# ScalarE pass loop of the MoE phase: order of the final-norm square root, the kept rows and the buffer waits in the extra passes

A Trainium2 kernel in raw Bass, reviewed for correctness before it was run.

## The reference

~~~python
import jax, jax.numpy as jnp
from jax import lax
import numpy as np
D_MODEL = 1024
BATCH = 1
SEQ = 512
DEPTH = 1
RWKV_HEADS = 8
RWKV_HEAD_DIM = 64
RWKV_WIDTH = RWKV_HEADS * RWKV_HEAD_DIM
DECAY_LORA = 32
ICLR_LORA = 32
VRES_LORA = 32
GATE_LORA = 96
SGU_GROUPS = 4
SGU_WIDTH = 256
SGU_CHUNK = 128
CONV_WIDTH = 256
CONV_KERNEL = 31
N_BRANCHES = 3
OFF_R = 0
OFF_K = OFF_R + RWKV_WIDTH
OFF_V = OFF_K + RWKV_WIDTH
OFF_WL = OFF_V + RWKV_WIDTH
OFF_AL = OFF_WL + DECAY_LORA
OFF_GL = OFF_AL + ICLR_LORA
RWKV_COLS = OFF_GL + GATE_LORA
OFF_SGU = RWKV_COLS
OFF_CONV = OFF_SGU + 2 * SGU_WIDTH
OFF_GATE = OFF_CONV + 2 * CONV_WIDTH
IN_COLS = OFF_GATE + N_BRANCHES * D_MODEL
OFF_VRES = IN_COLS
N_EXPERTS = 32
N_GROUPS = 4
EXPERTS_PER_GROUP = N_EXPERTS // N_GROUPS
TOP_K = 2
D_EXPERT = 512
EXPERT_BLOCK = 256
ALPHA = (2 * DEPTH) ** 0.25
BETA = (8 * DEPTH) ** -0.25
LN_EPS = 1e-5
GN_EPS = 64e-5
kernel_name = 'hybrid_rwkv7_sgu_conformer_grouped_moe'
def layer_norm(x, g, b):
    xf = x.astype(jnp.float32)
    mu = jnp.mean(xf, axis=-1, keepdims=True)
    var = jnp.mean(jnp.square(xf - mu), axis=-1, keepdims=True)
    return ((xf - mu) * lax.rsqrt(var + LN_EPS)).astype(x.dtype) * g + b
def token_shift_mix(p, mu):
    prev = jnp.pad(p, ((0, 0), (1, 0), (0, 0)))[:, :-1]
    return p + (prev - p) * mu
def wkv7_scan(r, decay, k, v, a, b):
    bsz, _, h, n = r.shape
    def step(state, inp):
        r_t, w_t, k_t, v_t, a_t, b_t = inp
        sa = jnp.einsum('bhvk,bhk->bhv', state, a_t)
        state = (state * w_t[:, :, None, :] + sa[..., None] * b_t[:, :, None, :]
                 + v_t[..., None] * k_t[:, :, None, :])
        return state, jnp.einsum('bhvk,bhk->bhv', state, r_t)
    xs = tuple(jnp.moveaxis(t, 1, 0) for t in (r, decay, k, v, a, b))
    _, y = lax.scan(step, jnp.zeros((bsz, h, n, n), jnp.float32), xs)
    return jnp.moveaxis(y, 0, 1)
def rwkv7_branch(r, k, v, wl, al, gl, w0, w_up, a0, a_up, g_up, k_k, k_a, r_k, gn_g, gn_b, w_o):
    f32 = jnp.float32
    bsz, seq, _ = r.shape
    def heads(t):
        return t.astype(f32).reshape(bsz, seq, RWKV_HEADS, RWKV_HEAD_DIM)
    w_log = -jax.nn.softplus(-(w0 + jnp.tanh(wl) @ w_up)) - 0.5
    decay = jnp.exp(-jnp.exp(heads(w_log)))
    iclr = jax.nn.sigmoid(a0 + al @ a_up)
    gate = jax.nn.sigmoid(gl) @ g_up
    kk = heads(k * k_k)
    kk = kk / jnp.maximum(jnp.sqrt(jnp.sum(kk * kk, axis=-1, keepdims=True)), 1e-12)
    kh = heads(k * (1 + (iclr - 1) * k_a))
    rh, vh, ah = heads(r), heads(v), heads(iclr)
    y = wkv7_scan(rh, decay, kh, vh, -kk, kk * ah)
    mu = jnp.mean(y, axis=-1, keepdims=True)
    var = jnp.mean(jnp.square(y - mu), axis=-1, keepdims=True)
    hn = (RWKV_HEADS, RWKV_HEAD_DIM)
    yn = (y - mu) * lax.rsqrt(var + GN_EPS) * gn_g.astype(f32).reshape(hn) + gn_b.astype(f32).reshape(hn)
    bonus = jnp.sum(rh * kh * r_k.astype(f32), axis=-1, keepdims=True) * vh
    out = (yn + bonus).reshape(bsz, seq, RWKV_WIDTH).astype(r.dtype) * gate
    return out @ w_o
def sgu_branch(pb, ln_g, ln_b, w_s, b_s, w_o):
    z = jax.nn.gelu(pb, approximate=False)
    u, v = z[..., :SGU_WIDTH], z[..., SGU_WIDTH:]
    v = layer_norm(v, ln_g, ln_b)
    bsz, seq, _ = v.shape
    vg = v.reshape(bsz, seq // SGU_CHUNK, SGU_CHUNK, SGU_GROUPS, SGU_WIDTH // SGU_GROUPS)
    causal = jnp.tril(jnp.ones((SGU_CHUNK, SGU_CHUNK), dtype=bool))
    w_c = jnp.where(causal, w_s, 0)
    mixed = jnp.einsum('gpq,bcqgd->bcpgd', w_c, vg) + jnp.transpose(b_s)[:, :, None]
    return (u * mixed.reshape(bsz, seq, SGU_WIDTH)) @ w_o
def conv_branch(pc, dw_kernel, dw_bias, ln_g, ln_b, w_o):
    h = pc[..., :CONV_WIDTH] * jax.nn.sigmoid(pc[..., CONV_WIDTH:])
    h = lax.conv_general_dilated(
        h, dw_kernel[:, None, :], window_strides=(1,), padding=[(CONV_KERNEL - 1, 0)],
        dimension_numbers=('NWC', 'WIO', 'NWC'), feature_group_count=CONV_WIDTH) + dw_bias
    h = jax.nn.silu(layer_norm(h, ln_g, ln_b))
    return h @ w_o
def grouped_moe(x, router_w, router_b, w_gate, w_up, w_down):
    bsz, seq, d = x.shape
    t = bsz * seq
    xf = x.reshape(t, d)
    scores = jax.nn.sigmoid((xf @ router_w).astype(jnp.float32))
    sel = (scores + router_b.astype(jnp.float32)).reshape(t, N_GROUPS, EXPERTS_PER_GROUP)
    group_score = jnp.sum(lax.top_k(sel, TOP_K)[0], axis=-1)
    grp = jnp.argmax(group_score, axis=-1)
    sel_in = jnp.take_along_axis(sel, grp[:, None, None], axis=1)[:, 0]
    _, local = lax.top_k(sel_in, TOP_K)
    expert = grp[:, None] * EXPERTS_PER_GROUP + local
    gate = jnp.take_along_axis(scores, expert, axis=1)
    gate = gate / jnp.sum(gate, axis=-1, keepdims=True)
    tk = t * TOP_K
    flat_e = expert.reshape(tk)
    flat_tok = jnp.repeat(jnp.arange(t, dtype=jnp.int32), TOP_K)
    flat_g = gate.reshape(tk)
    order = jnp.argsort(flat_e)
    e_sorted = flat_e[order]
    counts = jnp.bincount(flat_e, length=N_EXPERTS)
    padded = (counts + EXPERT_BLOCK - 1) // EXPERT_BLOCK * EXPERT_BLOCK
    pad_end = jnp.cumsum(padded)
    pad_start = pad_end - padded
    start = jnp.cumsum(counts) - counts
    dest = pad_start[e_sorted] + jnp.arange(tk, dtype=jnp.int32) - start[e_sorted]
    n_blocks = (tk + EXPERT_BLOCK - 1) // EXPERT_BLOCK + N_EXPERTS
    rows = n_blocks * EXPERT_BLOCK
    buf_tok = jnp.full((rows,), t, jnp.int32).at[dest].set(flat_tok[order])
    buf_gate = jnp.zeros((rows,), jnp.float32).at[dest].set(flat_g[order])
    block_expert = jnp.clip(
        jnp.searchsorted(pad_end, jnp.arange(n_blocks, dtype=jnp.int32) * EXPERT_BLOCK, side='right'),
        0, N_EXPERTS - 1)
    xb = jnp.take(xf, buf_tok, axis=0, mode='fill', fill_value=0).reshape(n_blocks, EXPERT_BLOCK, d)
    def expert_block(args):
        xblk, e = args
        h = jax.nn.silu(xblk @ w_gate[e]) * (xblk @ w_up[e])
        return h @ w_down[e]
    yb = lax.map(expert_block, (xb, block_expert)).reshape(rows, d)
    y = jnp.zeros((t, d), yb.dtype).at[buf_tok].add(yb * buf_gate[:, None].astype(yb.dtype), mode='drop')
    return y.reshape(bsz, seq, d)
def setup_inputs(seed: int = 0) -> dict:
    key = jax.random.key(seed)
    ks = iter(jax.random.split(key, 48))
    def nrm(shape, scale):
        return jax.random.normal(next(ks), shape, jnp.float32) * scale
    def uni(shape, lo, hi):
        return jax.random.uniform(next(ks), shape, jnp.float32, lo, hi)
    d, L = D_MODEL, DEPTH
    return {
        'x': nrm((BATCH, SEQ, d), 1.0),
        'w_in_first': nrm((d, IN_COLS), d ** -0.5),
        'w_in_rest': nrm((L - 1, d, IN_COLS + VRES_LORA), d ** -0.5),
        'rwkv_mu': uni((L, RWKV_COLS), 0.0, 1.0),
        'rwkv_mu_vres': uni((L - 1, VRES_LORA), 0.0, 1.0),
        'rwkv_w0': uni((L, RWKV_WIDTH), -5.0, 0.0),
        'rwkv_w_up': nrm((L, DECAY_LORA, RWKV_WIDTH), 0.5 * DECAY_LORA ** -0.5),
        'rwkv_a0': nrm((L, RWKV_WIDTH), 0.5),
        'rwkv_a_up': nrm((L, ICLR_LORA, RWKV_WIDTH), 0.5 * ICLR_LORA ** -0.5),
        'rwkv_g_up': nrm((L, GATE_LORA, RWKV_WIDTH), GATE_LORA ** -0.5),
        'rwkv_v0': nrm((L - 1, RWKV_WIDTH), 0.5),
        'rwkv_v_up': nrm((L - 1, VRES_LORA, RWKV_WIDTH), 0.5 * VRES_LORA ** -0.5),
        'rwkv_k_k': 0.85 + nrm((L, RWKV_WIDTH), 0.1),
        'rwkv_k_a': 1.0 + nrm((L, RWKV_WIDTH), 0.1),
        'rwkv_r_k': nrm((L, RWKV_HEADS, RWKV_HEAD_DIM), 0.1),
        'rwkv_gn_g': 1.0 + nrm((L, RWKV_WIDTH), 0.1),
        'rwkv_gn_b': nrm((L, RWKV_WIDTH), 0.01),
        'rwkv_w_o': nrm((L, RWKV_WIDTH, d), BETA * RWKV_WIDTH ** -0.5),
        'sgu_ln_g': 1.0 + nrm((L, SGU_WIDTH), 0.1),
        'sgu_ln_b': nrm((L, SGU_WIDTH), 0.01),
        'sgu_w': nrm((L, SGU_GROUPS, SGU_CHUNK, SGU_CHUNK), SGU_CHUNK ** -0.5),
        'sgu_b': 1.0 + nrm((L, SGU_GROUPS, SGU_CHUNK), 0.1),
        'sgu_w_o': nrm((L, SGU_WIDTH, d), BETA * SGU_WIDTH ** -0.5),
        'conv_dw': nrm((L, CONV_KERNEL, CONV_WIDTH), CONV_KERNEL ** -0.5),
        'conv_db': nrm((L, CONV_WIDTH), 0.01),
        'conv_ln_g': 1.0 + nrm((L, CONV_WIDTH), 0.1),
        'conv_ln_b': nrm((L, CONV_WIDTH), 0.01),
        'conv_w_o': nrm((L, CONV_WIDTH, d), BETA * CONV_WIDTH ** -0.5),
        'w_out': nrm((L, d, d), BETA * d ** -0.5),
        'ln1_g': 1.0 + nrm((L, d), 0.1),
        'ln1_b': nrm((L, d), 0.01),
        'router_w': nrm((d, N_EXPERTS), d ** -0.5),
        'router_b': nrm((N_EXPERTS,), 0.01),
        'moe_w_gate': nrm((L, N_EXPERTS, d, D_EXPERT), d ** -0.5),
        'moe_w_up': nrm((L, N_EXPERTS, d, D_EXPERT), d ** -0.5),
        'moe_w_down': nrm((L, N_EXPERTS, D_EXPERT, d), BETA * D_EXPERT ** -0.5),
        'ln2_g': 1.0 + nrm((L, d), 0.1),
        'ln2_b': nrm((L, d), 0.01),
    }
def reference(x, w_in_first, w_in_rest, rwkv_mu, rwkv_mu_vres, rwkv_w0, rwkv_w_up, rwkv_a0, rwkv_a_up,
              rwkv_g_up, rwkv_v0, rwkv_v_up, rwkv_k_k, rwkv_k_a, rwkv_r_k, rwkv_gn_g, rwkv_gn_b, rwkv_w_o,
              sgu_ln_g, sgu_ln_b, sgu_w, sgu_b, sgu_w_o, conv_dw, conv_db, conv_ln_g, conv_ln_b, conv_w_o,
              w_out, ln1_g, ln1_b, router_w, router_b, moe_w_gate, moe_w_up, moe_w_down, ln2_g, ln2_b):
    v_first = None
    for l in range(DEPTH):
        w_in = w_in_first if l == 0 else w_in_rest[l - 1]
        proj = x @ w_in
        pa = token_shift_mix(proj[..., :RWKV_COLS], rwkv_mu[l])
        r = pa[..., OFF_R:OFF_K]
        k = pa[..., OFF_K:OFF_V]
        v = pa[..., OFF_V:OFF_WL]
        wl = pa[..., OFF_WL:OFF_AL]
        al = pa[..., OFF_AL:OFF_GL]
        gl = pa[..., OFF_GL:RWKV_COLS]
        if l == 0:
            v_first = v
        else:
            vl = token_shift_mix(proj[..., OFF_VRES:], rwkv_mu_vres[l - 1])
            v = v + (v_first - v) * jax.nn.sigmoid(rwkv_v0[l - 1] + vl @ rwkv_v_up[l - 1])
        o_a = rwkv7_branch(r, k, v, wl, al, gl, rwkv_w0[l], rwkv_w_up[l], rwkv_a0[l], rwkv_a_up[l],
                           rwkv_g_up[l], rwkv_k_k[l], rwkv_k_a[l], rwkv_r_k[l], rwkv_gn_g[l], rwkv_gn_b[l],
                           rwkv_w_o[l])
        o_b = sgu_branch(proj[..., OFF_SGU:OFF_CONV], sgu_ln_g[l], sgu_ln_b[l], sgu_w[l], sgu_b[l], sgu_w_o[l])
        o_c = conv_branch(proj[..., OFF_CONV:OFF_GATE], conv_dw[l], conv_db[l], conv_ln_g[l], conv_ln_b[l],
                          conv_w_o[l])
        gates = jax.nn.sigmoid(proj[..., OFF_GATE:IN_COLS])
        merged = (gates[..., :D_MODEL] * o_a + gates[..., D_MODEL:2 * D_MODEL] * o_b
                  + gates[..., 2 * D_MODEL:] * o_c)
        x = layer_norm(ALPHA * x + merged @ w_out[l], ln1_g[l], ln1_b[l])
        moe_out = grouped_moe(x, router_w, router_b, moe_w_gate[l], moe_w_up[l], moe_w_down[l])
        x = layer_norm(ALPHA * x + moe_out, ln2_g[l], ln2_b[l])
    return x
_drawn_inputs = setup_inputs
def setup_inputs(seed=0):
    import zlib
    import numpy as np
    out = dict(_drawn_inputs(seed))
    spreads = {}
    factors = {'rwkv_w_up': 6.498,
     'rwkv_k_k': 3.744,
     'rwkv_gn_g': 2.758,
     'rwkv_gn_b': 24.944,
     'sgu_ln_g': 2.783,
     'sgu_ln_b': 22.682,
     'sgu_b': 2.94,
     'conv_db': 11.387,
     'conv_ln_b': 24.618,
     'ln2_b': 5.462,
     'conv_ln_g': 2.712}
    for name, (base, spread) in spreads.items():
        noise = np.random.default_rng([zlib.crc32(name.encode()), seed]).standard_normal(out[name].shape)
        drawn = base * np.exp(spread * noise) if base else spread * noise
        out[name] = __import__('jax').numpy.asarray(drawn.astype(out[name].dtype))
    for name, factor in factors.items():
        out[name] = (out[name] * factor).astype(out[name].dtype)
    return out
~~~

## The kernel before

This version deadlocked:

~~~text
DeadlockException: Deadlock detected!
simulate(): machine quiescent with 14 timeline(s) still parked — deadlock:
  core 0 I-2443: parked on SemWait { wait: SyncWait { sync_type: semaphore, id: 245, ant_name: Some("deviation"), wait_mode: sem_ge_reg, wait_value: None, wait_reg: Some("DVE_tmp_2440") }, receive_overhead_ns: 7 }
  core 0 I-2445: parked on DeviceAcquire { device: Engine { engine: DVE, component: WAIT_STAGE }, role: OTHER, parts: DeviceParts { mask: 65535, mode: 0 } }
  core 0 I-5617: parked on DeviceAcquire { device: Engine { engine: PE, component: WAIT_STAGE }, role: OTHER, parts: DeviceParts { mask: 65535, mode: 0 } }
  core 0 I-5617: parked on SemWait { wait: SyncWait { sync_type: semaphore, id: 242, ant_name: Some("half_stats"), wait_mode: sem_ge_reg, wait_value: None, wait_reg: Some("PE_tmp_5614") }, receive_overhead_ns: 29 }
  core 0 I-5618: parked on DeviceAcquire { device: Engine { engine: PE, component: WAIT_STAGE }, role: OTHER, parts: DeviceParts { mask: 65535, mode: 0 } }
  core 0 I-5623: parked on DeviceAcquire { device: Engine { engine: PE, component: WAIT_STAGE }, role: OTHER, parts: DeviceParts { mask: 65535, mode: 0 } }
  core 0 I-5631: parked on SemWait { wait: SyncWait { sync_type: semaphore, id: 97, ant_name: Some("barrier_Pool_Activation_PE_DVE_SP_release"), wait_mode: sem_ge_imm, wait_value: Some(1), wait_reg: None }, receive_overhead_ns: 0 }
[cut]
~~~

Parts that the change does not touch are left out, as marked.

~~~python
from contextlib import ExitStack
import numpy as np
import concourse.bass as bass
from concourse import mybir
F32 = mybir.dt.float32
I32 = mybir.dt.int32
U32 = mybir.dt.uint32
ALU = mybir.AluOpType
ACT = mybir.ActivationFunctionType
AX_X = mybir.AxisListType.X
ADD, SUB, MUL, MAX = ALU.add, ALU.subtract, ALU.mult, ALU.max
P = 128
T, D = 512, 1024
KT = D // P
TT = T // P
HD = 64
RW = 512
HP = RW // P
LORA_W, LORA_A, LORA_G = 32, 32, 96
SGU = 256
CONV, TAPS = 256, 31
OFF_WL = 3 * RW
OFF_GL = OFF_WL + LORA_W + LORA_A
OFF_SGU = OFF_GL + LORA_G
OFF_CONV = OFF_SGU + 2 * SGU
OFF_GATE = OFF_CONV + 2 * CONV
ALPHA = 2 ** 0.25
LN_EPS, GN_EPS = 1e-5, 64e-5
DECAY_SCALE = float(np.exp(-0.5))
N_EXP, GROUPS, TOPK, FE = 32, 4, 2, 512
PER_GROUP = N_EXP // GROUPS
SLOTS = 64
MORE = T * TOPK // SLOTS - 1
PASSES = N_EXP + MORE + 1
GU = KT * 2 * FE
WD = FE // P * D
CHUNK = 2 * 2 * FE
NCH = (GU + WD) // CHUNK
BIG = 1e30
MU, W0, A0, KK_, KA_, RK_, GNG, GNB, CDB, CLG, CLB, CDW = 0, 14, 18, 22, 26, 30, 34, 38, 42, 44, 46, 48
N_PAR = CDW + 2 * TAPS
CONSTS = {}
def constant_table():
    i, j = np.arange(P)[:, None], np.arange(P)[None, :]
    same64 = i // 64 == j // 64
    ic, jc = i % HD, np.arange(HD)[None, :]
    blocks = {
        "ident": i == j,
        "ident_twice": (i % 64) == np.arange(64)[None, :],
        "within16": (ic // 16 == jc // 16) & (jc < ic),
        "within16T": (ic // 16 == jc // 16) & (ic < jc),
# ... lines 52 to 58 left out
        "slot_iota": j % SLOTS + 0 * i,
        "iota": np.arange(64)[None, :] + np.zeros((P, 1)),
        "expert_left": N_EXP - np.arange(N_EXP)[None, :] + np.zeros((P, 1)),
        "group_left": GROUPS - np.arange(GROUPS)[None, :] + np.zeros((P, 1)),
        "half_row": 2 * (np.arange(P)[:, None] + P * (np.arange(TOPK * TT) % TT)[None, :]) - 4 * T,
        "multiples": SLOTS * np.arange(1, T // SLOTS)[None, :] + np.zeros((P, 1)),
        "half": np.arange(P)[:, None] // SLOTS,
    }
    at, parts = 0, []
# ... lines 68 to 72 left out
TABLE = constant_table()
FILL = {"prep": 13, "turned": 2, "scores": 5, "solve": 1, "chain": 1, "y": 3, "var": 0}
EARLY_FILL = {"v_norm": 8, "conv_sum": 8, "conv_sq": 4, "conv_norm": 12}
CHUNKS = T // HD
GATE_TILES, EARLY = 3 * D // P, 4
PAIR_GATES = (GATE_TILES - EARLY) // HP
FILL["var"] = PAIR_GATES * KT - sum(v * {"chain": CHUNKS - 1, "solve": 5}.get(k, 1) for k, v in FILL.items())
assert FILL["var"] >= 0 and sum(EARLY_FILL.values()) == EARLY * KT and (GATE_TILES - EARLY) % HP == 0
def column_tiles():
    tiles = [(OFF_CONV + P * i, P) for i in range(4)]
# ... lines 83 to 92 left out
TILES = column_tiles()
RING = 4
V_TILES = (4, 5)
# ... lines 96 to 101 left out
class Gates:
    def __init__(self):
        self.done = 0
    def step(self, n):
        first = self.done
        self.done += n
        return range(first, self.done)
def phase_of_gate(g):
    if g < EARLY:
# ... lines 111 to 113 left out
def program(nc, x_tok, xT, w_in, par, table, lora, rows, sgu_b, sgu_wT, w_o, w_out, router_w, zeros, w_gu, w_down, out):
    with ExitStack() as ctx:
        def sb(name, shape, dt=F32):
            return ctx.enter_context(nc.sbuf_tensor(name, shape, dt))
        def sem(name):
            return ctx.enter_context(nc.semaphore(name))
# ... lines 120 to 130 left out
        ARENA = 23100
# ... lines 132 to 134 left out
        proj = ctx.enter_context(nc.psum_tensor("proj", [P, 2, T], F32))
        bank = ctx.enter_context(nc.psum_tensor("bank", [P, 6, T], F32))
# ... lines 137 to 141 left out
        CLG_S, GNG_S, EPS_CONV, EPS_GN, MU_LATE = N_PAR, N_PAR + 2, N_PAR + 6, N_PAR + 7, N_PAR + 8
        WL, HALF = (slice(0, LORA_W + LORA_A), slice(P // 2, P // 2 + LORA_W + LORA_A)), T // 2
# ... lines 144 to 154 left out
        PADDED = T + TAPS - 1
# ... lines 156 to 177 left out
        KS, VS = (slice(0, HD), slice(HD, P)), (slice(HD, P), slice(0, HD))
# ... lines 179 to 181 left out
        V, AK = (per_chunk(HD) for _ in range(2))
        BR, KR = (per_chunk(P) for _ in range(2))
        L16, L16T, LX, ZT = (per_chunk(HD) for _ in range(4))
        E, ET = (arena[:, at:at + T].rearrange("p (h j n) -> p h j n", h=2, j=TT) for at in (8 * T, 10 * T))
# ... lines 186 to 199 left out
        SETS = 4
# ... lines 201 to 205 left out
        w_chunk = [pieces[NCH * b:NCH * (b + 1)] for b in range(SETS)]
        assert KT * D + KT * T == GU + WD == GATE_TILES * T and N_EXP % SETS == 0 and routing_at == GU + WD + 4 * CHUNK
        cut = Cut(routing_at)
        pass_hot = cut(8 * 3 * PASSES, r="p (n i q) -> p n i q", k=dict(n=8, i=3))
# ... lines 210 to 221 left out
        y_e, y_low = const[:, at:at + T], const[:, at + T:at + 2 * T]
        assert at == P + P // 2 and at + 2 * T <= TABLE.shape[1]
        raw_flat = raw[:, :, :].rearrange("p i n -> p (i n)")
        place = {"late": 0, "raw": 0}
# ... lines 226 to 249 left out
        x1_dram = nc.dram_tensor("x1_rows", (T * 2, D // 2), F32).ap()
        y_dram = nc.dram_tensor("y_rows", (T * 2, D // 2), F32).ap()
# ... lines 252 to 295 left out
        s_xeTp, s_xeT, s_hp, s_silu, s_h, s_hTp, s_hT, s_yp, s_ye, s_yst, s_ylow = map(
            sem, ["xeT_psum", "xeT_out", "h_psum", "silu_ready", "h_ready", "hT_psum", "hT_out", "ye_psum", "ye_ready",
                  "lower_rows_stored", "lower_rows_in"])
        s_stat, s_pair, s_dev, s_root, s_x2 = map(sem, ["half_stats", "pair_stats_psum", "deviation_in", "deviation", "x2_ready"])
        s_base, s_sum, s_gains = sem("lower_rows_summed"), sem("rows_summed"), sem("gains_in_psum")
        s_norm2, s_y0 = sem("last_norm_steps"), sem("lower_rows_zeroed")
# ... lines 302 to 375 left out
        def _(pool):
# ... lines 377 to 422 left out
            def gather(p):
                pool.tensor_copy(idx_now[:, 0:1], idx_tab[:, bass.ds(p, 1)]).then_inc(s_idx, 1)
                pool.wait_ge(s_idx, p + 1)
                pool.sem_inc(s_begun, 1)
                pool.indirect_dma_start(xe, None, x1_dram, bass.IndirectOffsetOnAxis(ap=idx_now[:, 0:1], axis=0),
                                        bounds_check=last_half_row, oob_is_err=False).then_inc(s_xe, 16)
            def next_tokens(p):
# ... lines 430 to 432 left out
                gather(p + 1)
            def lower_rows(p, first=False):
                pool.tensor_copy(up_now[:, 0:1], up_tab[:, bass.ds(p, 1)]).then_inc(s_up, 1)
                pool.wait_ge(s_up, p + 1)
                if not first:
                    pool.wait_ge(s_yst, p * 16)
                pool.sem_inc(s_begun, 1)
                pool.indirect_dma_start(y_low, None, y_dram, bass.IndirectOffsetOnAxis(ap=up_now[:, 0:1], axis=0),
                                        bounds_check=last_half_row, oob_is_err=False).then_inc(s_ylow, 16)
            def scatter_lower(p):
# ... lines 443 to 445 left out
                pool.sem_inc(s_begun, 1)
                pool.indirect_dma_start(y_dram, bass.IndirectOffsetOnAxis(ap=low_now[:, 0:1], axis=0), y_e, None,
                                        bounds_check=last_half_row, oob_is_err=False).then_inc(s_yst, 16)
            def scatter_out(p, first=False):
                if not first:
                    pool.wait_ge(s_ost, p * 16)
                pool.tensor_copy(out_now[:, 0:1], up_tab[:, bass.ds(p, 1)]).then_inc(s_outidx, 1)
                pool.wait_ge(s_outidx, p + 1)
                pool.wait_ge(s_x2, p + 1)
                pool.sem_inc(s_begun, 1)
                pool.indirect_dma_start(out_dram, bass.IndirectOffsetOnAxis(ap=out_now[:, 0:1], axis=0), x2, None,
                                        bounds_check=last_half_row, oob_is_err=False).then_inc(s_ost, 16)
            def one_pass(p, first=False):
                next_tokens(p + 1)
                scatter_lower(p)
                pool.wait_ge(s_ylow, p * 16 + 16)
                pool.wait_ge(s_base, p + 2)
                lower_rows(p + 1)
                scatter_out(p, first)
            gather(0)
            pool.wait_ge(s_more, 1)
            pool.memset(y_low, 0.0).then_inc(s_xe0, 1)
            next_tokens(0)
            pool.wait_ge(s_xe0, 2)
            pool.wait_ge(s_y0, 16 * (T // SLOTS))
            lower_rows(0, first=True)
            one_pass(0, first=True)
            with pool.Fori(1, N_EXP - 1) as i:
                one_pass(i)
            more = pool.value_load(more_i[0:1, 0:1], min_val=0, max_val=MORE)
            with pool.If(more > 0):
                with pool.Fori(0, more) as i:
                    one_pass(i + (N_EXP - 1))
            scatter_out(more + (N_EXP - 1))
            pool.wait_ge(s_ost, more * 16 + 16 * N_EXP)
            pool.wait_ge(s_yst, more * 16 + 16 * (N_EXP - 1))
            pool.wait_ge(s_ylow, more * 16 + 16 * N_EXP)
            pool.wait_ge(s_xe, more * 16 + 16 * (N_EXP + 1))
        @block.scalar
        def _(act):
            act.dma_start(par_sb[:, 0:N_PAR], par).then_inc(s_par, 16)
            act.dma_start(par_sb[WL[1], MU_LATE:MU_LATE + 2], par[WL[0], MU + 12:MU + 14]).then_inc(s_par, 16)
            state_ = {"phase": 0, "raw": 0, "seq": 0}
            def take(out, func, rows_=P, **kw):
                ph = state_["phase"]
                act.wait_ge(s_proj, ph + 1)
                n = SGU if 4 <= ph < 8 else T
                act.activation(out, proj[0:rows_, ph % 2, 0:n], func, **kw).then_inc(s_projfree, 1)
                state_["phase"] += 1
            def take_raw(rows_=P):
                n = state_["raw"]
                if n == 0:
                    act.wait_ge(s_pads, 2)
                if n >= 2:
                    act.wait_ge(s_rawfree, n - 1)
                ph = state_["phase"]
                act.wait_ge(s_proj, ph + 1)
                act.activation(raw[0:rows_, n % 2, 1:T + 1], proj[0:rows_, ph % 2, :], ACT.Copy).then_inc(s_projfree, 1)
                state_["phase"] += 1
                state_["raw"] += 1
            for i in range(2):
                take(conv_val[:, i, :], ACT.Copy)
            for i in range(2):
                take(conv_gate[:, i, :], ACT.Sigmoid)
            for c in range(TT):
                take(sgu_v[:, c, :], ACT.Gelu)
            for i in range(2):
                take(sgu_u[:, i, :], ACT.Gelu)
            act.wait_ge(s_pads, 2)
            ph = state_["phase"]
            act.wait_ge(s_proj, ph + 1)
            act.activation(raw[WL[0], 0, 1:HALF + 1], proj[WL[0], ph % 2, 0:HALF], ACT.Copy)
            act.activation(raw[WL[1], 0, 1:HALF + 2], proj[WL[1], ph % 2, 0:HALF + 1], ACT.Copy).then_inc(s_projfree, 1)
            state_["phase"] += 1
            state_["raw"] += 1
            take_raw(LORA_G)
            gate = Gates()
            def evac_gates(n):
                for mm in gate.step(n):
                    if mm % KT == KT - 1:
                        g = mm // KT
                        assert state_["phase"] == phase_of_gate(g)
                        take(gates[:, g, :], ACT.Sigmoid)
            act.wait_ge(s_vstat, 1)
            act.activation(sgu_rs, sgu_rs, ACT.Sqrt).then_inc(s_vroot, 1)
            evac_gates(EARLY_FILL["v_norm"])
            act.wait_ge(s_lora, 2)
            for half in WL:
                wl = wl_al[half.start:half.start + LORA_W, 0:HALF]
                ins = act.activation(wl, wl, ACT.Tanh)
            ins.then_inc(s_th, 1)
            act.activation(gl[0:LORA_G, :], gl[0:LORA_G, :], ACT.Sigmoid).then_inc(s_th, 1)
            evac_gates(EARLY_FILL["conv_sum"])
            evac_gates(EARLY_FILL["conv_sq"])
            act.wait_ge(s_scaled, 1)
            act.wait_ge(s_convvar, 1)
            act.activation(conv_rs, bank[:, 1, :], ACT.Sqrt, bias=par_col(EPS_CONV)).then_inc(s_convroot, 1)
            for i in range(2):
                act.wait_ge(s_convn, i + 1)
                act.wait_ge(s_scaled, 1)
                act.activation(conv_out[:, i, :], conv_sq[:, i, :], ACT.Silu, bias=par_col(CLB + i),
                               scale=par_col(CLG_S + i)).then_inc(s_convout, 1)
            evac_gates(EARLY_FILL["conv_norm"])
            act.wait_ge(s_early, 1)
            for hp in range(HP):
                take_raw()
                take_raw()
                act.wait_ge(s_z, hp + 1)
                act.activation(decay.rearrange("p (i t) -> p i t", i=2), bank[:, 0:2, 0:HALF], ACT.Sigmoid, bias=par_col(W0 + hp)).then_inc(s_decay, 1)
                act.activation(iclr.rearrange("p (i t) -> p i t", i=2), bank[:, 4:6, 0:HALF], ACT.Sigmoid, bias=par_col(A0 + hp)).then_inc(s_iclr, 1)
                act.wait_ge(s_cumlog, hp + 1)
                act.activation(cum, inv, ACT.Exp, scale=-DECAY_SCALE)
                act.activation(inv, inv, ACT.Exp, scale=DECAY_SCALE).then_inc(s_cum, 1)
                take_raw()
                act.wait_ge(s_ss, hp + 1)
                act.activation(norm, bank[:, 2, :], ACT.Sqrt).then_inc(s_norm, 1)
                evac_gates(FILL["prep"])
                act.wait_ge(s_tr, 4 * hp + 1)
                for h in range(2):
                    act.activation(X0[:, h, :, KS[h]],
                                   bank[:, 2, :].rearrange("p (j c) -> p j c", j=TT)[:, :, h * HD:(h + 1) * HD],
                                   ACT.Copy).then_inc(s_tma, 1)
                act.wait_ge(s_tr, 4 * hp + 2)
                act.activation(V, bank[:, 5, :].rearrange("p (j h n) -> p h j n", j=TT, h=2), ACT.Copy).then_inc(s_tma, 1)
                evac_gates(FILL["turned"])
                evac_gates(FILL["scores"])
                def out(stage, *copies):
                    for g in range(2):
                        act.wait_ge(s_dm, 22 * hp + 2 * (stage - 1) + g + 1)
                        for dst, b in copies:
                            d = dst(g)
                            n = d.shape[-1]
                            ins = act.activation(d, bank[:, 3 * g + b, 0:TT * n].rearrange("p (j n) -> p j n", j=TT), ACT.Copy)
                        ins.then_inc(s_da, 1)
                out(1, (lambda g: E[:, g], 0))
                out(2, (lambda g: L16[:, g], 0))
                out(3, (lambda g: X0[:, g, :, VS[g]], 1))
                evac_gates(FILL["solve"])
                out(4, (lambda g: E[:, g], 0))
                for n in (4, 5):
                    evac_gates(FILL["solve"])
                out(6, (lambda g: E[:, g], 1))
                out(7, (lambda g: Y0[:, g], 0))
                out(8, (lambda g: L16T[:, g], 1))
                for n in (8, 9):
                    evac_gates(FILL["solve"])
                out(10, (lambda g: Y1[:, g], 0))
                evac_gates(FILL["chain"] * (CHUNKS - 1))
                act.wait_ge(s_ymm, hp + 1)
                act.activation(ysq, bank[:, 3, :], ACT.Square).then_inc(s_yc, 1)
                evac_gates(FILL["y"])
                act.wait_ge(s_var, hp + 1)
                act.activation(yrs, bank[:, 1, :], ACT.Sqrt, bias=par_col(EPS_GN)).then_inc(s_yroot, 1)
                evac_gates(FILL["var"])
            for c in range(TT + 1):
                if c < TT:
                    act.wait_ge(s_lnvar, c + 1)
                    act.activation(ln_rs[:, c:c + 1], ln_rs[:, c:c + 1], ACT.Sqrt).then_inc(s_lnroot, 1)
                if c:
                    act.wait_ge(s_x1Tp, c)
                    b = 2 * ((c - 1) % 2)
                    act.activation(x1T[:, (c - 1) % 2, :, :], bank[:, b:b + 2, :].rearrange("p b (k t) -> p (b k) t", k=4), ACT.Copy).then_inc(s_x1T, 1)
                    act.dma_start(x1_dram.rearrange("(t h) d -> t (h d)", h=2)[(c - 1) * P:c * P, :], x1[:, c - 1, :]).then_inc(s_x1st, 16)
            act.wait_ge(s_scp, 1)
            act.activation(scores[:, :, :], bank[:, 4, 0:TT * N_EXP].rearrange("p (c e) -> p c e", c=TT), ACT.Sigmoid).then_inc(s_score, 1)
            def keep_rows(p, n):
                act.wait_ge(s_xe, p * 16 + 16)
                act.activation(x_now[n], xe, ACT.Copy, scale=ALPHA).then_inc(s_xnow, 1)
            def deviation(p):
                act.activation(warm[:, 2:3], warm[:, 0:1], ACT.Sqrt)
                act.wait_ge(s_dev, p + 1)
                act.activation(half_rs[:, 2:3], pair[:, 1:2], ACT.Sqrt, bias=half_rs[:, 1:2], scale=0.5).then_inc(s_root, 1)
            def one_pass(p, n, first=False):
                act.activation(warm[:, 1:2], warm[:, 0:1], ACT.Silu)
                act.wait_ge(s_hp, p + 1)
                act.activation(h_e, bank[:, 0, 0:FE // 2], ACT.Silu).then_inc(s_silu, 1)
                act.wait_ge(s_base, p + (2 if n is None else 1))
                keep_rows(p + 1, 0 if n is None else 1 - n)
                if first:
                    act.wait_ge(s_gains, 1)
                else:
                    act.wait_ge(s_yst, p * 16)
                    act.wait_ge(s_sum, p)
                if not first:
                    deviation(p - 1)
                act.wait_ge(s_yp, p + 2)
                act.activation(y_e, bank[:, 1, :], ACT.Copy, scale=gate_tab[:, bass.ds(p, 1)]).then_inc(s_ye, 1)
            act.wait_ge(s_more, 1)
            act.sem_inc(s_ye, 1)
            keep_rows(0, 0)
            one_pass(0, 0, first=True)
            one_pass(1, 1)
            with act.Fori(1, N_EXP // 2) as i:
                for n in range(2):
                    one_pass(act.snap(i * 2 + n, min_val=2, max_val=N_EXP - 1), n)
            more = act.value_load(more_i[0:1, 0:1], min_val=0, max_val=MORE)
            with act.If(more > 0):
                with act.Fori(0, more) as i:
                    one_pass(i + N_EXP, None)
            deviation(more + (N_EXP - 1))
        @block.vector
        def _(dve):
            seq = {"n": 0, "raw": 0}
            def then(ins):
                seq["n"] += 1
                ins.then_inc(s_dve, 1)
                dve.wait_ge(s_dve, seq["n"])
            dve.wait_ge(s_par, 32)
            dve.tensor_scalar(par_sb[:, CLG_S:CLG_S + 2], par_sb[:, CLG:CLG + 2], CONV ** 0.5, None, MUL)
            dve.memset(par_sb[:, EPS_CONV:EPS_CONV + 1], CONV * LN_EPS)
            dve.memset(par_sb[:, EPS_GN:EPS_GN + 1], HD * GN_EPS)
            dve.tensor_scalar(par_sb[:, GNG_S:GNG_S + 4], par_sb[:, GNG:GNG + 4], HD ** 0.5, None, MUL).then_inc(s_scaled, 1)
            dve.wait_ge(s_scaled, 1)
            dve.wait_ge(s_projfree, 4)
            dve.wait_ge(s_pads, 2)
            for i in range(2):
                dve.tensor_tensor(conv_in[:, i, TAPS - 1:PADDED], conv_val[:, i, :], conv_gate[:, i, :], MUL).then_inc(s_convin, 1)
            dve.wait_ge(s_convin, 2)
            for tap in range(TAPS):
                for i in range(2):
                    src, w = conv_in[:, i, tap:tap + T], par_col(CDW + TAPS * i + tap)
                    if tap >= 1:
                        dve.wait_ge(s_convacc, 2 * tap + i - 1)
                    if tap == 0:
                        ins = dve.tensor_scalar(conv_acc[:, i, :], src, w, par_col(CDB + i), MUL, ADD)
                    else:
                        ins = dve.scalar_tensor_tensor(conv_acc[:, i, :], src, w, conv_acc[:, i, :], MUL, ADD)
                    ins.then_inc(s_convacc, 1)
            def shift(dst, mu, rows_=P, done=None):
                n = seq["raw"]
                seq["raw"] += 1
                ph = 10 + n if n < 2 else 12 + EARLY + (3 + PAIR_GATES) * ((n - 2) // 3) + (n - 2) % 3
                dve.wait_ge(s_projfree, ph + 1)
                now, before = raw[0:rows_, n % 2, 1:T + 1], raw[0:rows_, n % 2, 0:T]
                then(dve.tensor_tensor(dst, before, now, SUB))
                dve.scalar_tensor_tensor(dst, dst, par_sb[0:rows_, MU + mu:MU + mu + 1], now, MUL, ADD).then_inc(s_rawfree, 1)
            dve.wait_ge(s_projfree, 8)
            for c in range(TT):
                ins = dve.bn_stats(sgu_stat[:, c, :], sgu_v[:, c, :])
            then(ins)
            for c in range(TT):
                ins = dve.bn_aggr(sgu_mv[:, c, :], sgu_stat[:, c, :])
            then(ins)
            dve.tensor_scalar(sgu_rs, sgu_mv[:, :, 1], LN_EPS, None, ADD).then_inc(s_vstat, 1)
            dve.wait_ge(s_vroot, 1)
            then(dve.reciprocal(sgu_rs, sgu_rs))
            for c in range(TT):
                ins = dve.tensor_scalar(sgu_v[:, c, :], sgu_v[:, c, :], sgu_mv[:, c, 0:1], sgu_rs[:, c:c + 1], SUB, MUL)
            then(ins)
            dve.wait_ge(s_small, 32)
            then(dve.tensor_tensor(sgu_v, sgu_v, sgu_ln[:, 0:1, :].broadcast_to([P, TT, SGU]), MUL))
            dve.tensor_tensor(sgu_v, sgu_v, sgu_ln[:, 1:2, :].broadcast_to([P, TT, SGU]), ADD).then_inc(s_vln, 1)
            dve.wait_ge(s_convsum, 1)
            for i in range(2):
                ins = dve.scalar_tensor_tensor(conv_acc[:, i, :], bank[:, 0, :], -1.0 / CONV, conv_acc[:, i, :], MUL, ADD)
            then(ins)
            for i in range(2):
                dve.tensor_tensor(conv_sq[:, i, :], conv_acc[:, i, :], conv_acc[:, i, :], MUL).then_inc(s_convsq, 1)
            seq["raw"] += 1
            dve.wait_ge(s_projfree, 11)
            for at, half in enumerate(WL):
                ins = dve.tensor_tensor(wl_al[half, 0:HALF], raw[half, 0, at:at + HALF], raw[half, 0, at + 1:at + 1 + HALF], SUB)
            then(ins)
            for at, (half, mu) in enumerate(zip(WL, (MU + 12, MU_LATE))):
                ins = dve.scalar_tensor_tensor(wl_al[half, 0:HALF], wl_al[half, 0:HALF], par_sb[half, mu:mu + 1],
                                               raw[half, 0, at + 1:at + 1 + HALF], MUL, ADD)
            ins.then_inc(s_rawfree, 1)
            shift(gl[0:LORA_G, :], 13, LORA_G)
            dve.wait_ge(s_rawfree, 2)
            dve.sem_inc(s_lora, 2)
            dve.wait_ge(s_convroot, 1)
            then(dve.reciprocal(conv_rs, conv_rs))
            for i in range(2):
                dve.tensor_tensor(conv_sq[:, i, :], conv_acc[:, i, :], conv_rs, MUL).then_inc(s_convn, 1)
            dve.wait_ge(s_mix, 1)
            dve.wait_ge(s_sgub, 64)
            dve.wait_ge(s_projfree, 10)
            for i in range(2):
                ins = dve.tensor_tensor(sgu_mix[:, i, :].rearrange("p (c q) -> p c q", c=TT),
                                        bank[:, 2 + i, :].rearrange("p (c q) -> p c q", c=TT),
                                        sgu_bias[:, i:i + 1, :].broadcast_to([P, TT, P]), ADD)
            then(ins)
            dve.tensor_tensor(sgu_out[:, :, :], sgu_mix, sgu_u, MUL).then_inc(s_early, 1)
            dve.wait_ge(s_early, 1)
            dve.wait_ge(s_convout, 2)
            dve.wait_ge(s_const, 16)
            chunked = "p (c n) -> p c n"
            then(dve.memset(carry, 1.0))
            then(dve.memset(carry[:, ::HD], 0.0))
            for hp in range(HP):
                shift(r_, 0 + hp)
                shift(k_, 4 + hp)
                dve.wait_ge(s_rawfree, 2 + 3 * hp + 2)
                then(dve.tensor_scalar(kk, k_, par_col(KK_ + hp), None, MUL))
                dve.tensor_tensor(sq, kk, kk, MUL).then_inc(s_sq, 1)
                dve.wait_ge(s_decay, hp + 1)
                dve.tensor_tensor_scan(inv, carry, decay, 0.0, MUL, ADD).then_inc(s_cumlog, 1)
                dve.wait_ge(s_iclr, hp + 1)
                then(dve.tensor_scalar(kh, iclr, 1.0, par_col(KA_ + hp), SUB, MUL))
                then(dve.scalar_tensor_tensor(kh, kh, 1.0, k_, ADD, MUL))
                dve.scalar_tensor_tensor(kkn, r_, par_col(RK_ + hp), kh, MUL, MUL).then_inc(s_pr, 1)
                shift(v_, 8 + hp)
                dve.wait_ge(s_norm, hp + 1)
                then(dve.tensor_scalar(norm, norm, 1e-12, None, MAX))
                then(dve.reciprocal(norm, norm))
                dve.wait_ge(s_cum, hp + 1)
                dve.wait_ge(s_bs, hp + 1)
                then(dve.scalar_tensor_tensor(kkn, kk, -1.0, norm, MUL, MUL))
                k3, c3, a3 = (v.rearrange(chunked, c=CHUNKS) for v in (kkn, cum, ar[:, 0, :]))
                dve.tensor_tensor(a3[:, :, 1:HD], k3[:, :, 1:HD], c3[:, :, 0:HD - 1], MUL)
                dve.tensor_copy(a3[:, :, 0:1], k3[:, :, 0:1])
                for h in range(2):
                    dve.tensor_tensor(ar[KS[h], 1 + h, :], r_[KS[h], :], cum[KS[h], :], MUL)
                then(dve.tensor_tensor(norm, iclr, inv, MUL))
                dve.scalar_tensor_tensor(bT, kkn, -1.0, norm, MUL, MUL)
                then(dve.tensor_tensor(kT, kh, inv, MUL))
                end = cum.rearrange(chunked, c=CHUNKS)[:, :, HD - 1:HD].broadcast_to([P, CHUNKS, HD])
                dve.tensor_tensor(bH.rearrange(chunked, c=CHUNKS), bT.rearrange(chunked, c=CHUNKS), end, MUL)
                dve.tensor_tensor(kH.rearrange(chunked, c=CHUNKS), kT.rearrange(chunked, c=CHUNKS), end, MUL)
                dve.wait_ge(s_rawfree, 2 + 3 * hp + 3)
                dve.tensor_tensor(bonus, bank[:, 3, :], v_, MUL).then_inc(s_ch, 1)
                for n, dst in enumerate((BR, KR)):
                    dve.wait_ge(s_tr, 4 * hp + 3 + n)
                    dve.tensor_copy(dst[:, :, :, 0:HD], bank[:, 3 + n, :].rearrange("p (j h n) -> p h j n", j=TT, h=2)).then_inc(s_tmd, 1)
                dve.wait_ge(s_sc, hp + 1)
                def mask(name, n=P):
                    at = CONSTS[name][0]
                    return const[:, at:at + n].unsqueeze(1).broadcast_to([P, 2 * TT, n])
                def both(t):
                    return t.rearrange("p h j n -> p (h j) n")
                ab, back = (bank[:, b:b + 2, :].rearrange("p h (j n) -> p (h j) n", j=TT) for b in (0, 3))
                dve.tensor_tensor(both(L16T), ab[:, :, 0:HD], mask("within16T", HD), MUL)
                dve.tensor_tensor(both(L16), back[:, :, 0:HD], mask("within16", HD), MUL)
                dve.tensor_tensor(both(LX), back[:, :, 0:HD], mask("across16", HD), MUL)
                dve.tensor_tensor(both(BR)[:, :, HD:P], ab[:, :, HD:P], mask("uptoT", HD), MUL).then_inc(s_scev, 1)
                dve.wait_ge(s_scev, 3 * hp + 1)
                dve.tensor_tensor(both(ZT), both(L16T), mask("ident_twice", HD), ADD).then_inc(s_scev, 1)
                for h in range(2):
                    ak = bank[:, 2 + 3 * h, :].rearrange("p (j n) -> p j n", j=TT)
# ... lines 785 to 836 left out
            for c in range(TT):
# ... lines 838 to 846 left out
                then(dve.bn_aggr(ln_mv[:, c, :], ln_stat[:, c, :]))
                dve.tensor_scalar(ln_rs[:, c:c + 1], ln_mv[:, c, 1:2], LN_EPS, None, ADD).then_inc(s_lnvar, 1)
                dve.wait_ge(s_lnroot, c + 1)
                then(dve.reciprocal(ln_rs[:, c:c + 1], ln_rs[:, c:c + 1]))
# ... lines 851 to 854 left out
                dve.tensor_tensor(x1[:, c, :], x1[:, c, :], ln_rows[:, 1, :], ADD).then_inc(s_x1, 1)
            def bc(name, shape, n=None):
                v = C(name) if n is None else C(name)[:, 0:n]
                return v.unsqueeze(1).broadcast_to([P, shape, n or CONSTS[name][1]])
            NG = TT * GROUPS
# ... lines 860 to 878 left out
            GATE_, RANK, QUOT, BASE, PASS_, LEFT, TMP, ROW = range(2, 10)
# ... lines 880 to 890 left out
            KC = TOPK * TT
# ... lines 892 to 917 left out
            EXTRA, INCL, FIRST, ZERO = range(4)
            NM = T // SLOTS - 1
# ... lines 920 to 945 left out
            dve.tensor_copy(gate_tab[:, :], tab[:, 2, :])
            dve.tensor_scalar(half_rs[:, 0:1], C("half"), 4.0 * T, None, ADD)
            dve.tensor_scalar(idx_tab[:, :], tab[:, 0, :], C("half"), 4.0 * T, ADD, ADD).then_inc(s_tab, 1)
            dve.tensor_scalar(up_tab[:, :], tab[:, 1, :], C("half"), 4.0 * T, ADD, ADD)
            lower = chosen[:, :, :].rearrange("p c e -> p (c e)")[:, 0:PASSES]
            then(dve.tensor_copy(lower, tab[:, 1, :]))
            then(dve.tensor_tensor(lower, tab[:, 0, :], lower, SUB))
            then(dve.tensor_scalar(low_tab[:, :], lower, half_rs[:, 0:1], None, ADD))
            dve.tensor_copy(more_i[:, :], count[:, INCL, N_EXP - 1:N_EXP]).then_inc(s_more, 1)
            dve.wait_ge(s_more, 1)
# ... lines 956 to 963 left out
            mean, dev_in, root = half_rs[:, 0:1], half_rs[:, 1:2], half_rs[:, 2:3]
            def finish(p, n, first=False):
                dve.wait_ge(s_xnow, p + 1)
                dve.wait_ge(s_ylow, p * 16 + 16)
                if not first:
                    dve.wait_ge(s_ost, p * 16)
                dve.tensor_tensor(x2, x_now[n], y_low, ADD).then_inc(s_base, 1)
# ... lines 971 to 978 left out
            def normed(p):
                dve.wait_ge(s_pair, p + 2)
                dve.tensor_scalar(mean, pair[:, 0:1], 0.5, None, MUL)
                dve.scalar_tensor_tensor(dev_in, pair[:, 0:1], -0.5, half_mv[:, 0:1], MUL, ADD).then_inc(s_norm2, 1)
                dve.wait_ge(s_norm2, p * 4 + 2)
# ... lines 984 to 999 left out
            dve.wait_ge(s_gains, 1)
            finish(0, 0, first=True)
            products(1)
            normed(0)
# ... lines 1004 to 1018 left out
        def _(pe):
# ... lines 1020 to 1210 left out
            for m in range(KT):
# ... lines 1212 to 1216 left out
                for n, src, k0, nk in parts:
                    if m == 0 and n == 0:
                        pe.wait_ge(s_out, HP)
                    for k in range(nk):
# ... lines 1221 to 1283 left out
            def one_pass(p, b, loads, last):
                pe.wait_ge(s_xeT, p + 1)
                gu = [v.rearrange("p (k h n) -> p k h n", k=2, h=2) for v in w_chunk[b][0:4]]
                for k in range(KT):
# ... lines 1288 to 1292 left out
                    if k == KT - 1:
                        ins.then_inc(s_hp, 1)
                    elif k % 2 == 1 and last:
                        ins.then_inc(s_used, 1)
                turn(p + 1)
# ... lines 1298 to 1307 left out
                for f in range(4):
                    if f % 2 == 0:
                        pe.wait_ge(s_w[b][4 + f // 2], loads)
                    for h in range(2):
                        ins = pe.matmul(bank[SLOTS * h:SLOTS * h + SLOTS, 1, :], hT[:, f % 2, SLOTS * (f // 2):SLOTS * (f // 2) + SLOTS],
                                        wd[f // 2][:, f % 2, h, :], start=(f == 0), stop=(f == 3))
                    if f == 1 and last:
                        ins.then_inc(s_used, 1)
                ins.then_inc(s_yp, 1)
# ... lines 1317 to 1319 left out
            def expert(e, b, loads):
                extra = pe.value_load(extra_i[0:1, bass.ds(e, 1)], min_val=0, max_val=MORE)
                first = pe.value_load(first_i[0:1, bass.ds(e, 1)], min_val=0, max_val=PASSES - 2)
                pe.wait_ge(s_yp, first + 1)
                pe.sem_inc(s_used, 1)
                with pe.If(extra > 0):
                    with pe.Fori(0, extra) as n:
                        one_pass(first + n, b, loads, False)
                one_pass(first + extra, b, loads, True)
            with pe.Fori(0, N_EXP // SETS) as i:
                for b in range(SETS):
# ... lines 1331 to 1336 left out
def kernel(**inputs):
# ... lines 1338 to 1354 left out
    arrays = {
# ... lines 1356 to 1360 left out
        "lora": lora,
        "rows": np.concatenate([a[n].reshape(-1) for n in ("sgu_ln_g", "sgu_ln_b", "ln1_g", "ln1_b", "ln2_g", "ln2_b", "router_b")])[None],
        "sgu_b": a["sgu_b"][0],
        "sgu_wT": a["sgu_w"][0].transpose(2, 0, 1),
# ... lines 1365 to 1374 left out
    for name, v in arrays.items():
        arrays[name] = v = np.ascontiguousarray(v)
        aps.append(nc.dram_tensor(name, v.shape, mybir.dt.from_np(v.dtype), kind="ExternalInput").ap())
    out = nc.dram_tensor("out", (T, D), F32, kind="ExternalOutput").ap()
# ... lines 1379 to 1382 left out
~~~

## The change

Each MoE pass ends in a layer norm whose square root runs on ScalarE one pass late, so that it overlaps the next pass's matmuls. The first 32 passes alternate two `x_now` buffers. The data-dependent extra passes (`n is None`) use only `x_now[0]`, so they must wait for the current pass's row sum before refilling it. The change issues `deviation(p - 1)` ahead of that wait in the extra passes and leaves the other passes as they were.

~~~diff
--- before.py
+++ after.py
@@ -618,16 +618,18 @@
             def one_pass(p, n, first=False):
                 act.activation(warm[:, 1:2], warm[:, 0:1], ACT.Silu)
                 act.wait_ge(s_hp, p + 1)
                 act.activation(h_e, bank[:, 0, 0:FE // 2], ACT.Silu).then_inc(s_silu, 1)
+                if n is None:
+                    deviation(p - 1)
                 act.wait_ge(s_base, p + (2 if n is None else 1))
                 keep_rows(p + 1, 0 if n is None else 1 - n)
                 if first:
                     act.wait_ge(s_gains, 1)
                 else:
                     act.wait_ge(s_yst, p * 16)
                     act.wait_ge(s_sum, p)
-                if not first:
+                if not first and n is not None:
                     deviation(p - 1)
                 act.wait_ge(s_yp, p + 2)
                 act.activation(y_e, bank[:, 1, :], ACT.Copy, scale=gate_tab[:, bass.ds(p, 1)]).then_inc(s_ye, 1)
             act.wait_ge(s_more, 1)
~~~

## The check

The check is the build for the chip, then a run in the instruction-level simulator with its race detector on. The run must end, and the outputs must be finite and agree with the reference within bounds. The ways it can end:

A. it passes
B. a data race: two accesses to the same memory (SBUF, PSUM or DRAM) that nothing orders, a PSUM bank conflict among them
C. a semaphore race: a wait that different increments can meet, or an increment or clear that is not ordered with a wait and can change what the wait sees
D. deadlock or hang: instructions wait on each other for ever, whether the build finds the cycle, the simulator stops, or the run times out
E. NaN or inf turns up in an output or on the way
F. wrong values: finite, but they differ from the reference by more than the check allows
G. a read of memory that was never written or still holds another tile's data, or an access out of bounds
H. the build refuses the kernel: no space, an operand or instruction that the hardware rules do not allow, or a check of the builder such as low-precision accumulation
I. the chip stops the program with an error

## The review, before the run

**The cycle being removed.** In an extra pass, ScalarE runs `act.wait_ge(s_base, p + (2 if n is None else 1))`. VectorE's first instruction of `finish(p)` increments `s_base`. The other waits on it fit one initial increment, so `p + 2` means that `finish(p)` has read `x_now[0]`.

The visible VectorE order is `finish(0, 0, first=True)`, `products(1)`, `normed(0)`. There is one `x2`, and `finish` waits `s_ost >= p * 16`, so `normed(p-1)` must precede `finish(p)`. `normed(p-1)` needs `s_root >= p`, which only `deviation(p-1)` gives. The old text placed that call after the `s_base` wait, which closes a cycle. The parked VectorE wait on "deviation" fits it.

**Extra-pass count.** PE is parked on `half_stats` at I-5617, close to the closing barrier at I-5631, so it is probably in its tail. SP already stands at the closing barrier. This suggests `more = 1`, with p = 32 as the only `None` trip.

**Trace of p = 32 after the change:**
- ScalarE: `s_hp >= 33`, then the Silu, then `deviation(31)` waits `s_dev >= 32`. In the deadlock VectorE was already at its `s_root` wait, so `s_dev` had been given while ScalarE stood at this same point.
- `s_root` = 32 lets `normed(31)` finish and `s_x2` reach 32. GpSimd's `scatter_out(31)` then brings `s_ost` to 512.
- `finish(32)`: `s_xnow >= 33` comes from pass 31's `keep_rows(32, 0)`. `s_ylow >= 528` comes from `lower_rows(32)`, issued before `scatter_out(31)`. `s_ost >= 512` is met. `s_base` reaches 34.
- ScalarE: `s_base >= 34` is met. `keep_rows(33, 0)` needs `s_xe >= 544`, the 34th gather, issued at the start of GpSimd's `one_pass(31)`. `s_yst >= 512`, `s_sum >= 32` and `s_yp >= 34` are met, and `y_e` is written.
- Tail: PE's pair matmul, `normed(32)`, `deviation(32)` with `s_dev >= 33`, then `scatter_out(32)`. GpSimd's final targets are `s_ost` 528, `s_yst` 512, `s_ylow` 528 and `s_xe` 544. They match 33, 32, 33 and 34 DMAs.

For `more > 1` each trip follows the same order, and `deviation(p-1)` depends on nothing later in ScalarE's pass p.

**Increment counts.** `deviation` runs once per index: passes 1 to 31 in the old place, extra passes in the new one, and once after the loop. The two conditions are exclusive. `first` is used only with n = 0, so no extra pass reaches index −1.

**Buffers.**
- `x_now[0]`: the refill still waits for `finish(p)`. Safe.
- `y_e`: the write is still behind `s_yst >= p * 16` and `s_sum >= p`. Neither wait protected `deviation`, and `s_dev >= p` already follows `finish(p-1)` on VectorE.
- `half_rs[:, 1:2]` and `[:, 2:3]`: handed over by `s_dev` and back by `s_root`. The next `normed` cannot start before the wait on `s_root`.
- `pair`: VectorE reads it before signalling `s_dev`, then ScalarE reads it. The next PE write waits for `s_stat` of a later `finish`, which comes after `s_root`.
- PSUM banks: the Trainium skill's PSUM page makes two engines in one bank and quadrant an error. The bank of `pair` is not shown. `deviation` already overlapped PE's down matmuls in ordinary passes, before `s_yp`, so the move adds no new kind of overlap.
- `h_e`: the Silu comes before the move. Unchanged.

**Build and numerics.** The same instructions with the same operands are emitted, only in another order. In the extra passes the Sqrt and Silu table warm-ups now both come before the Copy activation in `keep_rows`, which does not depend on which of them ran last. Arithmetic is unchanged.

**Least trusted place.** VectorE's extra-pass loop and PE's tail are not shown. `finish` must use `x_now[1]` for p = 31 and `x_now[0]` for p ≥ 32, to match `keep_rows`. The extra trip has never run to completion, so a race or a wrong value there could have been masked by the deadlock.

Chances: A 0.77, B 0.06, C 0.02, D 0.07, E 0.01, F 0.05, G 0.01, H 0.01, I 0.00.

Forecast: A

## The result

The version failed with a data race.

~~~text
RaceCondition: Single-core race (core 0)
WRITE(raw) without proper synchronization with prior op WRITE(raw) which is Activation instruction #364, but this WRITE is only synchronized with Activation instructions through #362.
Prior Instruction I-1182 : ACT Activation wait:S[rows_summed]>=R[Activation_tmp_1144] out=[dt.float32@raw_set+263:[[1026, 128], [1, 1]]] in=[dt.float32@raw_set+261:[[1026, 128], [1, 1]], 0, 1, 0] func=ActivationFunctionType.Sqrt 
Current Instruction I-1216 : ACT Activation out=[dt.float32@raw_set+263:[[1026, 128], [1, 1]]] in=[dt.float32@raw_set+261:[[1026, 128], [1, 1]], 0, 1, 0] func=ActivationFunctionType.Sqrt 
~~~

## The repair

A later version passed the same check. Against the failing version:

~~~diff
--- before.py
+++ after.py
@@ -605,28 +605,29 @@
                     act.wait_ge(s_x1Tp, c)
                     b = 2 * ((c - 1) % 2)
                     act.activation(x1T[:, (c - 1) % 2, :, :], bank[:, b:b + 2, :].rearrange("p b (k t) -> p (b k) t", k=4), ACT.Copy).then_inc(s_x1T, 1)
                     act.dma_start(x1_dram.rearrange("(t h) d -> t (h d)", h=2)[(c - 1) * P:c * P, :], x1[:, c - 1, :]).then_inc(s_x1st, 16)
             act.wait_ge(s_scp, 1)
             act.activation(scores[:, :, :], bank[:, 4, 0:TT * N_EXP].rearrange("p (c e) -> p c e", c=TT), ACT.Sigmoid).then_inc(s_score, 1)
             def keep_rows(p, n):
                 act.wait_ge(s_xe, p * 16 + 16)
                 act.activation(x_now[n], xe, ACT.Copy, scale=ALPHA).then_inc(s_xnow, 1)
-            def deviation(p):
-                act.activation(warm[:, 2:3], warm[:, 0:1], ACT.Sqrt)
+            def deviation(p, early=False):
+                if not early:
+                    act.activation(warm[:, 2:3], warm[:, 0:1], ACT.Sqrt)
                 act.wait_ge(s_dev, p + 1)
                 act.activation(half_rs[:, 2:3], pair[:, 1:2], ACT.Sqrt, bias=half_rs[:, 1:2], scale=0.5).then_inc(s_root, 1)
             def one_pass(p, n, first=False):
                 act.activation(warm[:, 1:2], warm[:, 0:1], ACT.Silu)
                 act.wait_ge(s_hp, p + 1)
                 act.activation(h_e, bank[:, 0, 0:FE // 2], ACT.Silu).then_inc(s_silu, 1)
                 if n is None:
-                    deviation(p - 1)
+                    deviation(p - 1, early=True)
                 act.wait_ge(s_base, p + (2 if n is None else 1))
                 keep_rows(p + 1, 0 if n is None else 1 - n)
                 if first:
                     act.wait_ge(s_gains, 1)
                 else:
                     act.wait_ge(s_yst, p * 16)
                     act.wait_ge(s_sum, p)
                 if not first and n is not None:
                     deviation(p - 1)
~~~

## Which parts matter

Each of these was run through the same check:

- only the part of the repair at lines 614 to 615 (from `def deviation(p):`) of the failing version: failed with a data race, as before

## Why

**The fault.** `deviation` does more than wait and compute the root. Its first line, `act.activation(warm[:, 2:3], warm[:, 0:1], ACT.Sqrt)`, writes a scratch column and stands before `act.wait_ge(s_dev, p + 1)`. The tool's addresses fit it: input at `raw_set+261`, output two columns on at `raw_set+263`, function Sqrt.

In passes 1 to 31 that write comes after `act.wait_ge(s_yst, p * 16)` and `act.wait_ge(s_sum, p)`. The change moved the whole of `deviation(p - 1)` in extra passes to just after the `h_e` Silu. There the scratch write has neither wait before it.

**Which instructions.** I-1182 carries a wait on `rows_summed` against a register. It is therefore the scratch Sqrt of an ordinary pass inside `act.Fori(1, N_EXP // 2)`. I-1216 carries no wait.

I-1216 belongs to an extra pass. The change alters only the `n is None` path, and the repair removes only that path's scratch Sqrt. The nearest earlier write to the column is an ordinary pass's, so this is the first extra trip, p = 32.

**The count.**
- Up to and including `keep_rows(0, 0)`, ScalarE's text issues 170 activations and 6 DMA starts, 176 in all. Pass 0 adds 4.
- Each later ordinary pass adds 6: warm Silu, `h_e` Silu, kept rows, warm Sqrt, root, `y_e`.
- If DMA starts are counted, pass 31 has its `h_e` Silu at #362, its kept rows at #363 and its scratch Sqrt at #364. These are the tool's two numbers.

**Why only through #362.** Before I-1216, ScalarE's last wait is `act.wait_ge(s_hp, p + 1)`. The before-last wait is `act.wait_ge(s_yp, p + 2)` in pass 31. PE's down matmuls of pass 31 need that pass's hidden activations, and the matmuls behind `s_hp` follow them in PE's text. PE's own waits are left out, but the tool's number fits that these vouch for that pass's `h_e` Silu and nothing later on ScalarE. The scratch Sqrt comes two instructions later. The checker does not take the order of ScalarE's queue alone as proof that the scratch Sqrt has completed.

In an ordinary pass, `s_sum >= p` closes this gap. The rows of pass p-1 are summed from that pass's `y_e`, which ScalarE writes after that pass's scratch Sqrt. The middle of `finish` is left out, so this chain is inferred.

**The repair.** It has two working parts: the parameter with `if not early:` on the scratch Sqrt, and the call `deviation(p - 1, early=True)`. Together they drop the scratch write from extra passes and keep the real root at its early place behind `s_dev`. The definition alone was run and failed with a data race as before. That is expected, because its default emits the same instructions while the call is unchanged. The call alone has no parameter to receive `early`; not run.

The repair takes away one of the two conflicting accesses. When extra passes run, the next scratch write is the one after the loop, and it now stands behind the `s_base`, `s_sum` and `s_dev` waits of those passes. No useful result is lost in the printed code, where nothing reads `warm[:, 2:3]`. The column serves as a warm-up for the Sqrt table, so any loss would be time, and none was measured.

An alternative is to put `act.wait_ge(s_dev, p + 1)` ahead of the scratch Sqrt in the early case; not run.

**What the runs say about the deadlock.** The passing version keeps `deviation` before the `s_base` wait, so that order does not deadlock in this check. The failing run stopped before it could show that.

## On a chip

Probably only the checker objects: both instructions run on ScalarE, write the root of the same `warm[:, 0:1]` into the same column, and no printed line reads that column. This rests on the code, and on the Trainium skill's PSUM page, which calls ScalarE's queue strict FIFO; no chip run is shown.

## The review in hindsight

The review put 0.06 on a race and went wrong at "Neither wait protected `deviation`, and `s_dev >= p` already follows `finish(p-1)` on VectorE." It assumed that all of `deviation` sits behind the `s_dev` wait. The function's first line is a write to `warm[:, 2:3]`, and the `s_dev` wait is its second line.

The review did mention the "Sqrt and Silu table warm-ups", but only as an order of table loads. `warm` is missing from its list of buffers, although every pass after pass 0 writes the same column again.

Asking which ScalarE instruction `s_hp >= 33` proves complete would have given the `h_e` Silu of pass 31. That comes two instructions before that pass's scratch Sqrt, whereas the old place also had `s_sum >= 32` in front of it.

Its reading of the deadlock and of the new order of `deviation` and `s_base` was right. The repaired version keeps that order and passes.

## What to carry to other kernels

When a helper is moved ahead of a wait, list every write in it, scratch outputs included, and ask what orders each one with its previous write at the new place. A wait may have covered a write only through a chain across other engines, and a wait inside the helper covers only the lines after it. The race detector here did not accept the order of one engine's queue as ordering between two writes of that engine. A throwaway destination that every trip writes again needs the same check as a real buffer.
